# A change to a kernel

A Trainium2 kernel in raw Bass. Each change is traced through the code before it is run; then its result is given, and at the end why.

## The inputs

From the reference program:

~~~python
D_MODEL = 1024
BATCH = 1
SEQ = 256
DEPTH = 2
D_CONV = 256
CONV_WIDTH = 3
D_SSM = 256
SSM_GROUP = 16
N_SSM_GROUPS = D_SSM // SSM_GROUP
SSM_STATE = 64
DT_MIN = 1e-3
DT_MAX = 1e-1
N_Q_HEADS = 8
N_KV_HEADS = 2
HEAD_DIM = 64
D_ATTN = N_Q_HEADS * HEAD_DIM
D_KV = N_KV_HEADS * HEAD_DIM
WINDOW = 128
BLOCK = 128
N_BRANCH = 3
D_FF = 2816
ALPHA = (2 * DEPTH) ** 0.25
BETA = (8 * DEPTH) ** -0.25
LN_EPS = 1e-5
D_IN = 3 * D_CONV + D_SSM + D_ATTN + 2 * D_KV + N_BRANCH * D_MODEL
kernel_name = 'hybrid_gated_conv_s5_swa_macaron_deepnorm'
~~~

The reference program's inputs, by name, type and shape:

~~~text
x: float32 [1, 256, 1024]
ffn1_w_gate: float32 [2, 1024, 2816]
ffn1_w_up: float32 [2, 1024, 2816]
ffn1_w_down: float32 [2, 2816, 1024]
ln1_g: float32 [2, 1024]
ln1_b: float32 [2, 1024]
w_in: float32 [2, 1024, 4864]
conv_w: float32 [2, 3, 256]
conv_b: float32 [2, 256]
ssm_a_re: float32 [2, 16, 64]
ssm_a_im: float32 [2, 16, 64]
ssm_log_dt: float32 [2, 16]
ssm_b_re: float32 [2, 16, 64, 16]
ssm_b_im: float32 [2, 16, 64, 16]
ssm_c_re: float32 [2, 16, 16, 64]
ssm_c_im: float32 [2, 16, 16, 64]
ssm_d: float32 [2, 256]
ssm_w_glu: float32 [2, 256, 256]
attn_sinks: float32 [2, 8]
w_br_conv: float32 [2, 256, 1024]
w_br_ssm: float32 [2, 256, 1024]
w_br_attn: float32 [2, 512, 1024]
w_out: float32 [2, 1024, 1024]
ln2_g: float32 [2, 1024]
ln2_b: float32 [2, 1024]
ffn2_w_gate: float32 [2, 1024, 2816]
ffn2_w_up: float32 [2, 1024, 2816]
ffn2_w_down: float32 [2, 2816, 1024]
ln3_g: float32 [2, 1024]
ln3_b: float32 [2, 1024]
~~~

## The kernel

This version passes the check below. Parts that the changes do not touch are left out, as marked.

~~~python
import math
from contextlib import ExitStack
import concourse.bass as bass
from concourse import mybir
F32 = mybir.dt.float32
F32R = mybir.dt.float32r
BF16 = mybir.dt.bfloat16
ALU = mybir.AluOpType
ACT = mybir.ActivationFunctionType
AX = mybir.AxisListType
P = 128
DEPTH, D, SEQ, DFF = 2, 1024, 256, 2816
KC = D // P
NT = SEQ // P
# ... lines 15 to 17 left out
PAIRS = ((4, 5), (6, 7), (0, 1), (2, 3))
SLOTS = 3
CHUNK = 2048
# ... lines 21 to 24 left out
LAYER_CHUNKS = 2 * FFN_CHUNKS + MIX_CHUNKS
# ... lines 26 to 32 left out
OFF_B, OFF_C, OFF_H, OFF_U, OFF_Q, OFF_K, OFF_G = 0, 256, 512, 768, 1024, 1536, 1792
HD, HEADS = 64, 8
# ... lines 35 to 41 left out
DMAS = [1] * LAYER_CHUNKS
# ... lines 43 to 49 left out
LANDED = [16 * sum(DMAS[_j] for _j in range(_k % SLOTS, _k + 1, SLOTS)) for _k in range(LAYER_CHUNKS)]
LANDED_LAYER = [16 * sum(DMAS[_s::SLOTS]) for _s in range(SLOTS)]
N_LN = 96
ROW_ARE, ROW_AIM, ROW_DT, ROW_CW, ROW_CB, ROW_D, N_SMALL = 0, 16, 32, 48, 60, 64, 68
class Events:
    def __init__(self, sem, layer, before=0, unit=1):
        self.sem, self.layer, self.before, self.unit = sem, layer, before, unit
    def at(self, l, n):
        return l * (self.layer * self.unit) + (n + self.before) * self.unit
# ... lines 59 to 64 left out
def trunk(nc, x, ffn1_w_gate, ffn1_w_up, ffn1_w_down, ln1_g, ln1_b, w_in, conv_w, conv_b,
# ... lines 66 to 69 left out
    with ctx:
# ... lines 71 to 79 left out
        raw = [sb(f"raw{s}", [P, CHUNK]) for s in range(SLOTS)]
        w_hi = [sb(f"w_hi{s}", [P, CHUNK], F32R) for s in range(SLOTS)]
        w_lo = [sb(f"w_lo{s}", [P, CHUNK], F32R) for s in range(SLOTS)]
        xT = sb("xT", [P, KC, 2, SEQ], F32R)
        xtok = sb("xtok", [P, NT, D])
# ... lines 85 to 112 left out
        rot_c, rot_s, first_w_hi, first_w_lo = overlay(
# ... lines 114 to 120 left out
        zero_b, uT = overlay([("zero_b", [P, 512], BF16)], [("uT", [P, 2, SEQ], F32)])
# ... lines 122 to 125 left out
        small_rows = tp[:, 1].rearrange("p a t -> p (a t)")[0:N_SMALL, 0:P]
        dt_rows = tp[:, 1].rearrange("p a t -> p (a t)")[ROW_DT:ROW_DT + 16, P:P + 2]
        lnT = sb("lnT", [P, 6, DEPTH, KC])
        smallT = sb("smallT", [P, N_SMALL])
        sc, bnst, mv, veps, rstd = overlay(
            [("sc", [P, 7, STATE_TILES], F32)],
            [("bnst", [P, NT, 2, 6], F32), ("mv", [P, NT, 2], F32), ("veps", [P, NT], F32), ("rstd", [P, NT], F32)])
# ... lines 133 to 136 left out
        cb_cur = sb("cb_cur", [P, 2])
        d_cur = sb("d_cur", [P, 2])
        ident = sb("ident", [P, P])
        mhalf = sb("mhalf", [P, 1])
        warm = sb("warm", [P, 1])
        ps = ctx.enter_context(nc.psum_tensor("ps", [P, 8, 512], F32))
        hid_dram = nc.dram_tensor("hid_dram", (4, 32, 4, P), F32, kind="Internal").ap()
# ... lines 144 to 151 stand in the diff
        layer_landed = Events(sem("layer_landed"), 7, unit=16)
        glu_landed = Events(sem("glu_landed"), 1, unit=16)
        zeros_made = Events(sem("zeros_made"), 1)
        gb_landed = Events(sem("gb_landed"), 6, unit=16)
        consts_made = sem("consts_made")
        zero_made, ident_made = sem("zero_made"), sem("ident_made")
        rows_made, pro_tp, pro_small = (
            sem("rows_made"), sem("pro_tp"), sem("pro_small"))
        hi_made = Events(sem("hi_made"), LAYER_CHUNKS)
        lo_made = Events(sem("lo_made"), LAYER_CHUNKS, before=SLOTS)
        used = Events(sem("used"), LAYER_CHUNKS, before=SLOTS)
# ... lines 163 to 171 left out
        res_made = Events(sem("res_made"), 3 * NT)
        var_made = Events(sem("var_made"), 3 * NT)
        rstd_made = Events(sem("rstd_made"), 3 * NT)
        xn_made = Events(sem("xn_made"), 3 * 4)
        tp_made = Events(sem("tp_made"), 3 * NT, before=NT)
        tp_upper = Events(sem("tp_upper"), 3 * NT, before=NT)
        xTf_dve = Events(sem("xTf_dve"), 3 * 2)
        xTf_act = Events(sem("xTf_act"), 3 * 6)
        x_hi = Events(sem("x_hi"), 3 * 8, before=8)
        x_lo = Events(sem("x_lo"), 3 * 8, before=8)
# ... lines 182 to 184 left out
        second_hi, second_lo = Events(sem("second_hi"), 3, before=1), Events(sem("second_lo"), 3, before=1)
# ... lines 186 to 233 left out
        def cols(slot):
            return slot[:, :].rearrange("p (c n) -> p c n", c=KC)
        def wide(slot):
            return slot[:, :].rearrange("p (c n) -> p c n", c=2)
        def paired(slot):
            return slot[:, :].rearrange("p (c n) -> p c n", c=4)
        block = ctx.enter_context(nc.Block())
# ... lines 241 to 251 stand in the diff
                slot = k % SLOTS if slot is None else slot
                sp.wait_ge(lo_made.sem, lo_made.at(l, k - SLOTS + 1))
                sp.sem_inc(carried, 1)
                for dst, src in parts(raw[slot]):
                    sp.dma_start(dst, src).then_inc(landed[slot], 16)
            def at_layer(w, l):
                return w[bass.ds(l, 1)].rearrange("a r n -> (a r) n")
            def columns(w, l, c0):
                return lambda r: [(cols(r), at_layer(w, l).rearrange("(c p) n -> p c n", p=P)[:, :, bass.ds(c0, 256)])]
            def gate_up(w_gate, w_up, l, upper, c0):
                def parts(r):
                    for n, w in enumerate((w_gate, w_up)):
                        src = at_layer(w, l).rearrange("(c p) n -> p c n", p=P)
                        yield paired(r)[:, :, n * 256:n * 256 + 256], src[:, 4 * upper:4 * upper + 4, bass.ds(c0, 256)]
                return parts
            def rows(w, l, r0):
                return lambda r: [(wide(r), at_layer(w, l)[bass.ds(r0, 256)].rearrange("(c p) n -> p c n", p=P))]
            def load_norm(l, g, b):
                for n, v in enumerate((g, b)):
                    sp.dma_start(gb[:, n, :], v[bass.ds(l, 1)].to_broadcast([P, D])).then_inc(gb_landed.sem, 16)
            def turn_hidden(l, n):
                sp.wait_ge(blocks_made.sem, blocks_made.at(l, n))
                for a in range(4):
                    sp.dma_start(hid_dram.rearrange("g i a r -> a i g r")[a],
                                 hid_blocks[32 * a:32 * a + 32, :].rearrange("i (g r) -> i g r", g=4)
                                 ).then_inc(blocks_out.sem, 16)
                sp.wait_ge(blocks_out.sem, blocks_out.at(l, n))
                sp.dma_start(hid_turned, hid_dram.rearrange("g i a r -> (g i) (a r)")).then_inc(h_turned.sem, 16)
# ... lines 280 to 294 stand in the diff
                    load(l, k0 + i * 3 - 1, gate_up(w_gate, w_up, l, 1, i * 256), 2)
                    turn_hidden(l, f * (STEPS - 1) + i - 1)
                    load(l, k0 + i * 3, gate_up(w_gate, w_up, l, 0, i * 256), 0)
                    load(l, k0 + i * 3 + 1, rows(w_down, l, i * 256 - 256), 1)
                before_last()
                load(l, k0 + FFN_CHUNKS - 1, rows(w_down, l, DFF - 256))
                turn_hidden(l, (f + 1) * (STEPS - 1))
            def q_columns(l, a):
                def parts(r):
                    src = at_layer(w_in, l).rearrange("(c p) n -> p c n", p=P)
                    for m in range(2):
                        for hf in range(2):
                            c0, to = OFF_Q + (4 * hf + 2 * a + m) * HD, (2 * m + hf) * HD
# ... lines 308 to 318 left out
            def attn_columns(l, half):
                def parts(r):
                    n = slice(512 * half, 512 * half + 512)
                    for hf in range(2):
                        src = at_layer(w_br_attn, l)[hf * 256:hf * 256 + 256]
# ... lines 324 to 331 left out
            for l in range(DEPTH):
                def params():
                    if l:
                        sp.wait_ge(xn_made.sem, xn_made.at(l, 0))
# ... lines 336 to 343 left out
                    sp.dma_start(sinks[:, :], attn_sinks[bass.ds(l, 1)].to_broadcast([P, HEADS])).then_inc(small, 16)
                def norm1():
                    sp.wait_ge(x_made.sem, x_made.at(l, 1))
# ... lines 347 to 349 left out
                def vectors():
                    dma = sp.dma_start
                    dma(dt_rows[:, :], ssm_log_dt.rearrange("l (t g) -> (l t) g", g=2)).then_inc(small_landed, 16)
                    for row, v in ((ROW_ARE, ssm_a_re), (ROW_AIM, ssm_a_im)):
                        dma(small_rows[row:row + 16, :],
                            v.rearrange("l (t g) s -> (l t) (g s)", g=2)).then_inc(small_landed, 16)
                    dma(small_rows[ROW_CW:ROW_CW + 12, :],
                        conv_w.rearrange("l w (c p) -> (l w c) p", p=P)).then_inc(small_landed, 16)
                    for row, v in ((ROW_CB, conv_b), (ROW_D, ssm_d)):
                        dma(small_rows[row:row + 4, :], v.rearrange("l (c p) -> (l c) p", p=P)).then_inc(small_landed, 16)
                    for n, v in enumerate((ln1_g, ln1_b, ln2_g, ln2_b, ln3_g, ln3_b)):
                        dma(ln_rows[16 * n:16 * n + 16, :],
                            v.rearrange("l (c p) -> (l c) p", p=P)).then_inc(small_landed, 16)
# ... lines 363 to 367 left out
                for p in range(GATE_PAIRS):
                    load(l, MIX0 + PAIR0 + 2 * p, gate_pair(l, p, 1))
                    load(l, MIX0 + PAIR0 + 2 * p + 1, gate_pair(l, p, 0))
                    if p == 3:
                        sp.wait_ge(yc_made.sem, yc_made.at(l, 1))
# ... lines 373 to 379 left out
                def norm2():
                    sp.wait_ge(sum_made.sem, sum_made.at(l, 2))
                    load_norm(l, ln2_g, ln2_b)
                def norm3():
                    sp.wait_ge(x_made.sem, x_made.at(l, 3))
                    load_norm(l, ln3_g, ln3_b)
                load_ffn(l, 1, ffn2_w_gate, ffn2_w_up, ffn2_w_down, norm2, nothing, norm3)
            sp.wait_ge(out_made, 1)
            sp.dma_start(out[0, 0:P, :], xtok[:, 0, :]).then_inc(out_stored, 16)
            for h in range(2):
                part = slice(h * 512, h * 512 + 512)
                sp.wait_ge(out_made, 2 + h)
                sp.dma_start(out[0, P:2 * P, part], xtok[:, 1, part]).then_inc(out_stored, 16)
            sp.wait_ge(out_stored, 16 * 3)
        @block.tensor
        def _(pe):
            mm = nc.tensor.matmul
            def take(l, k):
                pe.wait_ge(lo_made.sem, lo_made.at(l, k + 1))
            def project(slot, bank):
# ... lines 400 to 407 left out
                last.then_inc(used.sem, 1)
            def by_token(t, c, hi, lo, o):
                h, w, tok = cols(hi)[:, c, :], cols(lo)[:, c, :], slice(t * P, t * P + P)
# ... lines 411 to 413 left out
            def gate_up(hi, lo, t, c, bank):
                h, w = paired(hi)[:, c % 4, :], paired(lo)[:, c % 4, :]
                o, tok = ps[:, bank, :], slice(t * P, t * P + P)
                mm(o, xT[:, c, 0, tok], h, start=c == UPPER_FIRST[0], stop=False, skip_group_check=True)
                mm(o, xT[:, c, 0, tok], w, start=False, stop=False, skip_group_check=True)
                return mm(o, xT[:, c, 1, tok], h, start=False, stop=c == UPPER_FIRST[-1], skip_group_check=True)
            def first_gate_up(l, norm, t, p):
                pe.wait_ge(x_lo.sem, x_lo.at(l, 8 * norm + 4 * t + p + 1))
                hi, lo = (first_w_hi, first_w_lo) if p < 2 else (w_hi[0], w_lo[0])
                for c in PAIRS[p]:
                    last = gate_up(hi, lo, t, c, t)
                if t and p % 2:
                    last.then_inc(used.sem, 1)
            def accumulate(slot, buf, start=False, stop=False, tiles=range(NT), halves=((0, 1),)):
                h, w = wide(w_hi[slot]), wide(w_lo[slot])
                for t in tiles:
                    for half in halves:
                        for c in range(2):
                            tok = slice(t * P, t * P + P)
                            for left, right, first in ((rows_hi, h, True), (rows_hi, w, False), (rows_lo, h, False)):
                                for n in half:
                                    last = mm(acc[:, t, n, :], left[:, buf, c, tok], right[:, c, n * 512:n * 512 + 512],
                                              start=start and first and c == 0,
                                              stop=stop and left is rows_lo and c == 1, skip_group_check=True)
                        if half == (0,):
                            last.then_inc(acc_done.sem, 1)
                return last
# ... lines 441 to 450 stand in the diff
                    if c == KC - 1:
                        last.then_inc(tp_upper.sem, 1)
                last.then_inc(tp_made.sem, 1)
            def gate_up_by_token(l, f, norm):
                k0 = FFN0[f]
                take(l, k0)
                first_gate_up(l, norm, 0, 0)
                first_gate_up(l, norm, 0, 1)
                pe.wait_ge(second_lo.sem, second_lo.at(l, 2 * f))
                first_gate_up(l, norm, 0, 2)
                transposes(l, norm, 1)
                take(l, k0 + 1)
                first_gate_up(l, norm, 0, 3)
                for p in range(4):
                    first_gate_up(l, norm, 1, p)
            def gate_up_of_input():
# ... lines 467 to 492 stand in the diff
                    gate_up_of_input()
                else:
                    gate_up_by_token(l, f, norm)
                def half(slot, upper):
                    for t in range(NT):
                        for c in range(4 * upper, 4 * upper + 4):
                            last = gate_up(w_hi[slot], w_lo[slot], t, c, 4 + t)
                        if t == 0:
                            first_tile = last
                    last.then_inc(used.sem, 1)
                    return first_tile
                def turn_hidden(n, t, bank):
                    pe.wait_ge(h_made.sem, h_made.at(l, n))
                    for m in range(2):
                        at = m * SEQ + t * P
                        last = nc.tensor.transpose(ps[:, bank, at:at + P], hid[:, m, t * P:t * P + P], ident[:, :])
                    last.then_inc(hT_done.sem, 1)
                def step(i):
                    pe.wait_ge(h_made.sem, h_made.at(l, s0 + i))
                    take(l, k0 + i * 3 - 1)
                    half(2, 1)
                    take(l, k0 + i * 3)
                    return half(0, 0)
# ... lines 516 to 528 stand in the diff
                accumulate(1, 0, start=True).then_inc(used.sem, 1)
                with pe.Fori(2, STEPS - 1) as i:
                    step(i)
                    down(i)
                    accumulate(1, 0).then_inc(used.sem, 1)
                step(STEPS - 1).then_inc(half_used.sem, 1)
                turn_hidden(s0 + STEPS, 0, 6)
# ... lines 536 to 538 left out
                take(l, k0 + FFN_CHUNKS - 1)
                pe.wait_ge(h_lo.sem, h_lo.at(l, s0 + STEPS))
                accumulate(2, 1, stop=True, tiles=(0,), halves=((0,), (1,))).then_inc(acc_done.sem, 1)
                accumulate(1, 0, tiles=(1,)).then_inc(used.sem, 1)
# ... lines 543 to 545 left out
                accumulate(2, 1, stop=True, tiles=(1,), halves=((1,),)).then_inc(used.sem, 1)
            for l in range(DEPTH):
                ffn(l, 0, -1, lambda: transposes(l, 0, 0))
                def first_products(t, p):
                    pe.wait_ge(x_lo.sem, x_lo.at(l, 4 * t + p + 1))
# ... lines 551 to 553 left out
                    if t and p % 2:
                        last.then_inc(used.sem, 1)
# ... lines 556 to 578 left out
                def gate_by_token():
                    take(l, MIX0 + GT)
                    pe.wait_ge(proj_read.sem, proj_read.at(l, GT - 1))
                    slot = (MIX0 + GT) % SLOTS
# ... lines 583 to 585 left out
                    last.then_inc(used.sem, 1)
                def gates_upper(p):
                    take(l, MIX0 + PAIR0 + 2 * p)
                    slot = (MIX0 + PAIR0 + 2 * p) % SLOTS
# ... lines 590 to 593 left out
                    last.then_inc(used.sem, 1)
                def gates_lower(p):
                    take(l, MIX0 + PAIR0 + 2 * p + 1)
                    slot = (MIX0 + PAIR0 + 2 * p + 1) % SLOTS
                    for t in range(NT):
                        for c in range(4):
                            last = gate_up(w_hi[slot], w_lo[slot], t, c, 5 - t)
                        last.then_inc((used if t else tile_done).sem, 1)
# ... lines 602 to 621 left out
                def transpose_probs(S, parts, g0):
                    for g in range(parts):
                        b = (6, 7, 0, 1, 2, 3)[g0 + g]
                        for n in range(4):
                            i = 4 * g + n
                            src = S[:, i // 2, (i % 2) * P:(i % 2) * P + P] if parts == 4 else S[:, i, :]
# ... lines 628 to 697 left out
                def branch(half, y, kc, yc, bank, slot):
                    h, w = paired(w_hi[slot]), paired(w_lo[slot])
                    for t in range(NT):
                        o, tok = ps[:, bank + t, :], slice(t * P, t * P + P)
# ... lines 702 to 707 left out
                def attention(half):
# ... lines 709 to 714 left out
                    branch(half, y_attn, range(4), 0, 2, (MIX0 + ATTN[half]) % SLOTS).then_inc(used.sem, 1)
# ... lines 716 to 723 left out
                def states_out(half):
# ... lines 725 to 729 left out
                    branch(half, y_cs, range(2, 4), 2, 4, (MIX0 + CONV_SSM[half]) % SLOTS).then_inc(used.sem, 1)
# ... lines 731 to 753 left out
                output(0).then_inc(used.sem, 1)
                output(1, (0,))
                turn_sums(1)
                output(1, (1,)).then_inc(used.sem, 1)
                output(2, (0,))
                output(3, (0,), ((0,), (1,))).then_inc(acc_done.sem, 1)
                output(2, (1,)).then_inc(used.sem, 1)
                output(3, (1,), ((0,),))
                transposes(l, 1, 0)
                output(3, (1,), ((1,),)).then_inc(used.sem, 1)
                ffn(l, 1, 1, lambda: transposes(l, 2, 0) if l < DEPTH - 1 else None)
        @block.scalar
        def _(sc_):
            act_ = nc.scalar.activation
            def split(l, k, slot=None, land=None, after=None):
                s = k % SLOTS if slot is None else slot
                n = LANDED[k] if land is None else land
                sc_.wait_ge(landed[s], l * LANDED_LAYER[s] + n)
                sc_.wait_ge(used.sem, used.at(l, (k - SLOTS if after is None else after) + 1))
                nc.scalar.copy(w_hi[s][:, :], raw[s][:, :]).then_inc(hi_made.sem, 1)
            def split_halves(l, stage):
                k = K0[stage] + 1
                sc_.wait_ge(landed[1], l * LANDED_LAYER[1] + LANDED[k])
                sc_.wait_ge(used.sem, used.at(l, k - 1 - SLOTS + 1))
                for n, made in ((slice(0, CHUNK // 2), second_hi), (slice(CHUNK // 2, CHUNK), hi_made)):
                    nc.scalar.copy(w_hi[0][:, n], raw[1][:, n]).then_inc(made.sem, 1)
            def split_first(l, stage):
                sc_.wait_ge(landed[0], l * LANDED_LAYER[0] + LANDED[K0[stage]])
                hi = kv_w_hi if stage == 1 else first_w_hi
                nc.scalar.copy(hi[:, :], raw[0][:, :]).then_inc(hi_made.sem, 1)
# ... lines 784 to 791 left out
            def last_hidden_hi(l, n, t, bank):
                sc_.wait_ge(hT_done.sem, hT_done.at(l, n))
                tok = slice(t * P, t * P + P)
                nc.scalar.copy(rows_hi[:, 1, :, tok], ps[:, bank, :].rearrange("p (m t) -> p m t", m=2)[:, :, tok]
                               ).then_inc(h_hi.sem, 1)
            def discretise(l):
                sc_.wait_ge(in_made.sem, in_made.at(l, 1))
                act_(sc[:, 0, :], in_cur[:, 2, :], ACT.Exp).then_inc(state_act.sem, 1)
                sc_.wait_ge(state_dve.sem, state_dve.at(l, 1))
                act_(st_cur[:, 0], sc[:, 1, :], ACT.Exp).then_inc(state_act.sem, 1)
                sc_.wait_ge(state_dve.sem, state_dve.at(l, 2))
                act_(st_cur[:, 2], sc[:, 2, :], ACT.Sin).then_inc(state_act.sem, 1)
                act_(sc[:, 3, :], sc[:, 2, :], ACT.Sin, scale=0.5).then_inc(state_act.sem, 1)
            def ffn(l, f, ahead):
# ... lines 806 to 812 stand in the diff
                    split(l, k0 + i * 3 + 1, 1, LANDED[k0 + 1] + i * 16)
                    hidden_hi(l, b0 + i)
                    split(l, k0 + i * 3 + 2, 2, LANDED[k0 + 2] + i * 32)
                    silu(l, s0 + i + 1, pair(k0 + i * 3))
                    split(l, k0 + i * 3 + 3, 0, LANDED[k0] + i * 32 + 32)
                step(1)
# ... lines 819 to 822 left out
                split(l, k0 + FFN_CHUNKS - 2)
                hidden_hi(l, b0 + STEPS - 1)
                split(l, k0 + FFN_CHUNKS - 1)
# ... lines 826 to 830 left out
            def x_split(ks, t):
                tok = slice(t * P, t * P + P)
                nc.scalar.copy(xT[:, ks, 0, tok], xTf[:, ks, tok]).then_inc(x_hi.sem, 1)
            def norm(l, norm_):
# ... lines 835 to 842 left out
                sc_.wait_ge(tp_upper.sem, tp_upper.at(l, norm_ * NT + 1))
                evacuate(0, 0, 1)
                evacuate(0, 1, 2)
                sc_.wait_ge(tp_made.sem, tp_made.at(l, norm_ * NT + 1))
                evacuate(0, 2, 3)
                evacuate(0, 3, 4)
                sc_.wait_ge(tp_upper.sem, tp_upper.at(l, norm_ * NT + 2))
                evacuate(1, 0, 5)
                evacuate(1, 1, 6)
                for p in (2, 3):
                    sc_.wait_ge(xTf_dve.sem, xTf_dve.at(l, norm_ * 2 + p - 1))
                    x_split(slice(PAIRS[p][0], PAIRS[p][1] + 1), 1)
            def turn_input():
# ... lines 856 to 876 stand in the diff
                ffn(l, 0, lambda: split_first(l, 1))
                split_halves(l, 1)
                norm(l, 0)
                def bank(k):
                    return ps[:, 4 + k % 2, :]
                def read(k, dst):
                    sc_.wait_ge(used.sem, used.at(l, MIX0 + k + 1))
                    nc.scalar.copy(dst, bank(k).rearrange("p (m t) -> p m t", m=2)).then_inc(proj_read.sem, 1)
                def gate_first(k, src, dst):
                    sc_.wait_ge(used.sem, used.at(l, MIX0 + k + 1))
                    act_(dst, src, ACT.Sigmoid).then_inc(proj_read.sem, 1)
                def gate(p, t):
                    if t:
                        sc_.wait_ge(used.sem, used.at(l, MIX0 + PAIR0 + 2 * p + 2))
                    else:
                        sc_.wait_ge(tile_done.sem, tile_done.at(l, p + 1))
                    act_(gates[:, p + 1, t, :], ps[:, 5 - t, :], ACT.Sigmoid).then_inc(proj_read.sem, 1)
# ... lines 894 to 919 left out
                sc_.wait_ge(used.sem, used.at(l, MIX0 + GS + 1))
# ... lines 921 to 923 left out
                nc.scalar.copy(vz[:, :, 1, HD:P], kv[:, :, P + HD:2 * P]).then_inc(proj_read.sem, 1)
# ... lines 925 to 938 left out
                nc.scalar.copy(kz[HD:P, 1, :], ps[HD:P, 0, 0:SEQ]).then_inc(kz_made.sem, 1)
# ... lines 940 to 956 left out
                act_(esink[:, :, :], esink[:, :, :], ACT.Exp).then_inc(exp_made.sem, 1)
# ... lines 958 to 984 left out
                nc.scalar.copy(y_cs[:, 0:2, 0, :], cv_h[:, :, :]).then_inc(yc_hi.sem, 1)
# ... lines 986 to 992 left out
                act_(sw[:, 0, 0], td[:, 0], ACT.Gelu_apprx_tanh).then_inc(gelu_made.sem, 1)
# ... lines 994 to 996 left out
                act_(td[:, 0], ps[:, 0, :].rearrange("p (m t) -> p m t", m=2), ACT.Sigmoid).then_inc(glu_sig.sem, 1)
                sc_.wait_ge(ys_made.sem, ys_made.at(l, 1))
                nc.scalar.copy(y_cs[:, 2:4, 0, :], td[:, 1]).then_inc(ys_hi.sem, 1)
                split(l, MIX0 + 21)
                def sum_hi_(j):
                    sc_.wait_ge(sT_done.sem, sT_done.at(l, j + 1))
                    if j >= 2:
                        sc_.wait_ge(used.sem, used.at(l, MIX0 + OUT[j - 2] + 1))
# ... lines 1005 to 1024 left out
        def _(pool):
            links = Chain()
            tt, memset = nc.gpsimd.tensor_tensor, nc.gpsimd.memset
            memset(zero_b[:, :], 0.0).then_inc(zero_made, 1)
            memset(ident[:, :], 0.0).then_inc(pool_chain, 1)
# ... lines 1030 to 1042 left out
            def deviations(l, norm_):
                for t in range(NT):
                    pool.wait_ge(var_made.sem, var_made.at(l, norm_ * NT + t + 1))
                    tt(rstd[:, t:t + 1], veps[:, t:t + 1], mhalf[:, :], ALU.pow).then_inc(rstd_made.sem, 1)
            for l in range(DEPTH):
                pool.wait_ge(cur_made.sem, cur_made.at(l, 1))
                n = 1
                while n < SEQ:
                    k = min(STATE_TILES, 512 // n)
                    for t in range(0, STATE_TILES, k):
# ... lines 1053 to 1062 left out
                        tt(rot_c[:, tl, n:2 * n], t0, t1, ALU.subtract).then_inc(pool_chain, 1)
# ... lines 1064 to 1071 left out
                pool.sem_inc(rot_made.sem, 1)
# ... lines 1073 to 1078 left out
        def _(dve):
            links = Chain()
            tt, ts, stt = nc.vector.tensor_tensor, nc.vector.tensor_scalar, nc.vector.scalar_tensor_tensor
            copy = nc.vector.tensor_copy
            def f32(t):
                return t.bitcast(F32)
            def rest(l, k, slot=None):
                s = k % SLOTS if slot is None else slot
                dve.wait_ge(hi_made.sem, hi_made.at(l, k + 1))
                tt(w_lo[s][:, :], raw[s][:, :], f32(w_hi[s][:, :]), ALU.subtract).then_inc(lo_made.sem, 1)
            def rest_halves(l, stage):
                k = K0[stage] + 1
                def half(lower):
                    if lower:
                        dve.wait_ge(hi_made.sem, hi_made.at(l, k + 1))
                    else:
                        dve.wait_ge(second_hi.sem, second_hi.at(l, stage))
                    n, made = (slice(CHUNK // 2, CHUNK), lo_made) if lower else (slice(0, CHUNK // 2), second_lo)
                    tt(w_lo[0][:, n], raw[1][:, n], f32(w_hi[0][:, n]), ALU.subtract).then_inc(made.sem, 1)
                return half
            def rest_first(l, stage, between=None):
                dve.wait_ge(hi_made.sem, hi_made.at(l, K0[stage] + 1))
# ... lines 1101 to 1105 left out
                last.then_inc(lo_made.sem, 1)
# ... lines 1107 to 1112 left out
            def blocks_turned(l, n):
                dve.wait_ge(h_made.sem, h_made.at(l, n))
                nc.vector.transpose(hid_blocks.rearrange("p (g b j) -> p g b j", g=4, b=4),
                                    hid[:, :, :].rearrange("p m (t g j) -> p g (m t) j", t=NT, g=4)
                                    ).then_inc(blocks_made.sem, 1)
            def hidden_lo(l, n):
                dve.wait_ge(h_hi.sem, h_hi.at(l, n))
                tt(rows_lo[:, 0].rearrange("p m (t a j) -> p (m t) a j", t=NT, a=4), hid_by_row,
                   f32(rows_hi[:, 0]).rearrange("p m (t a j) -> p (m t) a j", t=NT, a=4), ALU.subtract
                   ).then_inc(h_lo.sem, 1)
            def last_hidden_lo(l, n, t, bank):
                dve.wait_ge(h_hi.sem, h_hi.at(l, n))
                tok = slice(t * P, t * P + P)
                tt(rows_lo[:, 1, :, tok], ps[:, bank, :].rearrange("p (m t) -> p m t", m=2)[:, :, tok],
# ... lines 1127 to 1135 stand in the diff
                    hidden_lo(l, s0 + i)
                    rest(l, k0 + i * 3 + 2, 2)
                    hidden(l, s0 + 1 + i)
                    blocks_turned(l, s0 + 1 + i)
                    rest(l, k0 + i * 3 + 3, 0)
                step(1)
                if early:
# ... lines 1143 to 1157 left out
            def x_rest(l, norm_, t, p):
                dve.wait_ge(x_hi.sem, x_hi.at(l, norm_ * 8 + 4 * t + p + 1))
                ks, tok = slice(PAIRS[p][0], PAIRS[p][1] + 1), slice(t * P, t * P + P)
                tt(xT[:, ks, 1, tok], xTf[:, ks, tok], f32(xT[:, ks, 0, tok]), ALU.subtract).then_inc(x_lo.sem, 1)
            def norm(l, norm_, k, scale, second=None, final=False, gap=None):
# ... lines 1163 to 1168 left out
                def deviation(t):
                    dve.wait_ge(dve_chain, links.next())
                    dve.sem_inc(carried, 1)
# ... lines 1172 to 1174 left out
                def normalise(t, at):
                    dve.wait_ge(rstd_made.sem, rstd_made.at(l, norm_ * NT + t + 1))
                    ts(xtok[:, t, at], xtok[:, t, at], mv[:, t, 0:1], rstd[:, t:t + 1], ALU.subtract, ALU.mult
                       ).then_inc(xn_made.sem, 1)
                def centred(t):
# ... lines 1180 to 1182 left out
                    dve.wait_ge(rstd_made.sem, rstd_made.at(l, norm_ * NT + t + 1))
# ... lines 1184 to 1186 left out
                def residual_stats(t, h, wait, between=None):
# ... lines 1188 to 1191 left out
                    if h:
                        dve.wait_ge(res_made.sem, res_made.at(l, norm_ * NT + t + 1))
# ... lines 1194 to 1197 left out
                def last_used():
                    dve.wait_ge(used.sem, used.at(l, k + 1))
# ... lines 1200 to 1242 left out
                if final:
                    centred(1)
                    finished(1, slice(0, D // 2))
                    finished(1, slice(D // 2, D))
            def turned(l, norm_):
                dve.wait_ge(tp_made.sem, tp_made.at(l, norm_ * NT + 2))
                for p in (2, 3):
                    for c in PAIRS[p]:
                        last = ts(xTf[:, c, P:2 * P], ps[:, 4, c * P:c * P + P],
                                  ln_cur[:, 2 * (norm_ % 3), c:c + 1], ln_cur[:, 2 * (norm_ % 3) + 1, c:c + 1],
                                  ALU.mult, ALU.add)
                    last.then_inc(xTf_dve.sem, 1)
                    x_rest(l, norm_, 1, p - 2)
# ... lines 1256 to 1280 stand in the diff
                copy(smallT[:, :], ps[:, 7, P:P + N_SMALL]).then_inc(pro_small, 1)
                dve.wait_ge(pro_small, 1)
            def scaled_back(l, norm_):
                dve.wait_ge(gb_landed.sem, gb_landed.at(l, 2 * norm_ + 2))
                dve.wait_ge(tp_made.sem, tp_made.at(l, norm_ * NT + NT))
                gain, shift = (gb[:, n, :].rearrange("p (o d) -> p o d", o=1).to_broadcast([P, NT, D]) for n in (0, 1))
                tt(xtok[:, :, :], xtok[:, :, :], gain, ALU.mult).then_inc(dve_chain, 1)
                dve.wait_ge(dve_chain, links.next())
                tt(xtok[:, :, :], xtok[:, :, :], shift, ALU.add).then_inc(x_made.sem, 1)
# ... lines 1290 to 1300 stand in the diff
                    copy(ln_cur[:, :, :], lnT[:, :, bass.ds(l, 1), :].rearrange("p n a c -> p n (a c)"))
                    copy(cw_cur[:, :, :].rearrange("p w c -> p (w c)"), smallT[:, bass.ds(l * 6 + ROW_CW, 6)])
                    copy(cb_cur[:, :], smallT[:, bass.ds(l * 2 + ROW_CB, 2)])
                    copy(d_cur[:, :], smallT[:, bass.ds(l * 2 + ROW_D, 2)])
                    states = smallT[:, 0:ROW_CW].rearrange("p (n l t) -> p n l t", n=3, l=DEPTH)
                    copy(in_cur[:, :, :], states[:, :, bass.ds(l, 1), :].rearrange("p n a t -> p n (a t)")
                         ).then_inc(in_made.sem, 1)
                def discretise():
# ... lines 1309 to 1318 left out
                    dve.wait_ge(dve_chain, after(ts(sc[:, 5, :], sc[:, 5, :], ROUND, None, ALU.subtract)))
# ... lines 1320 to 1331 left out
                    copy(rot_s[:, :, 0], sin).then_inc(cur_made.sem, 1)
                    tt(sc[:, 6, :], mag, sin, ALU.mult)
                    dve.wait_ge(dve_chain, after(tt(sc[:, 5, :], mag, cos, ALU.mult)))
                    dve.wait_ge(dve_chain, after(ts(sc[:, 5, :], sc[:, 5, :], 1.0, None, ALU.subtract)))
# ... lines 1336 to 1360 left out
                def early():
                    currents()
                    if not l:
                        dve.sem_inc(x_made.sem, 1)
# ... lines 1365 to 1376 left out
                def turn_in(q):
# ... lines 1378 to 1386 left out
                    tt(sw[:, q % 2, 1], td[:, :, 1, :], tp[:, :, 0, :], ALU.subtract).then_inc(dve_chain, 1)
# ... lines 1388 to 1400 left out
                def scaled_scores(S, n, bank, keys):
# ... lines 1402 to 1404 left out
                    src = ps[:, bank:bank + HEADS * k // 512, :].rearrange("p b (h k) -> p (b h) k", k=k)
                    stt(S[:, :, :], src, HD ** -0.5, band, ALU.mult, ALU.add).then_inc(s_made.sem, 1)
                def attn_rest(n, blk):
                    dve.wait_ge(ya_hi.sem, ya_hi.at(l, n))
                    tok = slice(blk * P, blk * P + P)
                    tt(y_attn[:, :, 1, tok], ps[:, 3, :].rearrange("p (m q) -> p m q", m=4),
                       f32(y_attn[:, :, 0, tok]), ALU.subtract).then_inc(ya_lo.sem, 1)
# ... lines 1412 to 1417 left out
                def chunk_done(k):
                    return used.sem, used.at(l, MIX0 + k + 1)
# ... lines 1420 to 1422 left out
                def sum_rest(j):
                    dve.wait_ge(sum_hi.sem, sum_hi.at(l, j + 1))
                    bank = (0, 1, 6, 7)[j]
                    tt(rows_lo[:, j % 2], ps[:, bank, :].rearrange("p (m t) -> p m t", m=2), f32(rows_hi[:, j % 2]),
                       ALU.subtract).then_inc(sum_lo.sem, 1)
# ... lines 1428 to 1488 left out
                tt(y_cs[:, 0:2, 1, :], cv_h[:, :, :], f32(y_cs[:, 0:2, 0, :]), ALU.subtract).then_inc(yc_lo.sem, 1)
# ... lines 1490 to 1500 left out
                tt(y_cs[:, 2:4, 1, :], td[:, 1], f32(y_cs[:, 2:4, 0, :]), ALU.subtract).then_inc(ys_lo.sem, 1)
# ... lines 1502 to 1553 left out
~~~

## The check

Each version is built for the chip and then run in the instruction-level simulator with its race detector on. The run must end, and the outputs must be finite and agree with the reference within bounds. A version can fail by a data race, a semaphore race, a deadlock, NaN or inf, wrong values, a read of memory that it has not written, or a refusal by the build. The simulator fills memory that was never written with NaN and refuses most reads of bytes that still belong to an earlier tile.

## Change 1, to the kernel above

~~~diff
--- before.py
+++ after.py
@@ -144,8 +144,10 @@
         acc = ps[:, 0:4, :].rearrange("p (t h) n -> p t h n", t=NT)
         def sem(name):
             return ctx.enter_context(nc.semaphore(name))
-        x_landed = [sem(f"x_landed{t}") for t in range(NT)]
-        first_landed = [sem(f"first_landed{c}") for c in range(2)]
+        x_upper = [sem(f"x_upper{t}") for t in range(NT)]
+        x_lower = sem("x_lower")
+        first_landed, second_landed = sem("first_landed"), sem("second_landed")
+        third_hi, third_lo = sem("third_hi"), sem("third_lo")
         first_hi, first_lo = sem("first_hi"), sem("first_lo")
         small_landed, out_stored = sem("small_landed"), sem("out_stored")
         landed = [sem(f"landed{s}") for s in range(SLOTS)]
@@ -241,11 +243,15 @@
         @block.sync
         def _(sp):
             first = [w[0].rearrange("(c p) n -> p c n", p=P) for w in (ffn1_w_gate, ffn1_w_up)]
-            sp.dma_start(xtok[:, 0, :], x[0, 0:P, :]).then_inc(x_landed[0], 16)
-            for c in range(2):
-                for n in range(2):
-                    sp.dma_start(paired(raw[0])[:, c, n * 256:n * 256 + 256], first[n][:, 4 + c, 0:256]
-                                 ).then_inc(first_landed[c], 16)
+            def first_columns_of(c0, n, slot):
+                for i in range(2):
+                    yield (paired(raw[slot])[:, c0 % 4:c0 % 4 + n, i * 256:i * 256 + 256], first[i][:, c0:c0 + n, 0:256])
+            def load_upper(t):
+                sp.dma_start(xtok[:, t, D // 2:D], x[0, t * P:t * P + P, D // 2:D]).then_inc(x_upper[t], 16)
+            load_upper(0)
+            for dst, src in first_columns_of(4, 2, 0):
+                sp.dma_start(dst, src).then_inc(first_landed, 16)
+            load_upper(1)
             sp.sem_inc(lo_made.sem, SLOTS)
             sp.sem_inc(used.sem, SLOTS)
             def load(l, k, parts, slot=None):
@@ -280,15 +286,18 @@
             def load_ffn(l, f, w_gate, w_up, w_down, after_two, after_step, before_last):
                 k0 = FFN0[f]
                 if l == 0 and f == 0:
-                    load(l, k0, lambda r: [(paired(r)[:, 2:4, n * 256:n * 256 + 256], first[n][:, 6:8, 0:256])
-                                           for n in range(2)])
-                    sp.dma_start(xtok[:, 1, :], x[0, P:2 * P, :]).then_inc(x_landed[1], 16)
+                    load(l, k0, lambda r: first_columns_of(6, 2, 0))
+                    sp.dma_start(xtok[:, :, 0:D // 2], x[0].rearrange("(t p) d -> p t d", p=P)[:, :, 0:D // 2]
+                                 ).then_inc(x_lower, 16)
+                    for dst, src in first_columns_of(0, 2, 1):
+                        sp.dma_start(dst, src).then_inc(second_landed, 16)
+                    load(l, k0 + 1, lambda r: first_columns_of(2, 2, 1))
                 else:
                     load(l, k0, gate_up(w_gate, w_up, l, 1, 0))
-                load(l, k0 + 1, gate_up(w_gate, w_up, l, 0, 0))
+                    load(l, k0 + 1, gate_up(w_gate, w_up, l, 0, 0))
                 load(l, k0 + 2, gate_up(w_gate, w_up, l, 1, 256))
+                load(l, k0 + 3, gate_up(w_gate, w_up, l, 0, 256))
                 after_two()
-                load(l, k0 + 3, gate_up(w_gate, w_up, l, 0, 256))
                 load(l, k0 + 4, rows(w_down, l, 0))
                 after_step()
                 with sp.Fori(2, STEPS) as i:
@@ -441,10 +450,7 @@
             def transposes(l, norm, t):
                 b = 6 - 2 * t
                 for c in UPPER_FIRST:
-                    if l == 0 and norm < 0:
-                        if c == 4:
-                            pe.wait_ge(x_landed[t], 16)
-                    elif c % 4 == 0:
+                    if c % 4 == 0:
                         pe.wait_ge(xn_made.sem, xn_made.at(l, norm * 4 + 2 * t + (1 if c else 2)))
                     last = nc.tensor.transpose(ps[:, b + c // 4, (c % 4) * P:(c % 4) * P + P],
                                                xtok[:, t, c * P:c * P + P], ident[:, :])
@@ -467,26 +473,56 @@
                 def zeros(n):
                     for _ in range(n):
                         mm(ps[:, 1, :], zero_b[:, 0:P], zero_b[:, :], start=True, stop=True, skip_group_check=True)
+                def turn(t, upper):
+                    for c in range(4):
+                        k = 4 * upper + c
+                        last = nc.tensor.transpose(ps[:, 6 - 2 * t + upper, c * P:c * P + P],
+                                                   xtok[:, t, k * P:k * P + P], ident[:, :])
+                    last.then_inc((tp_upper if upper else tp_made).sem, 1)
                 pe.wait_ge(zero_made, 1)
-                zeros(8)
+                zeros(6)
                 pe.wait_ge(ident_made, 1)
-                transposes(0, -1, 0)
-                zeros(9)
-                pe.wait_ge(x_lo.sem, x_lo.at(0, -8 + 1))
-                for c in PAIRS[0]:
+                pe.wait_ge(x_upper[0], 16)
+                turn(0, 1)
+                zeros(3)
+                pe.wait_ge(x_upper[1], 16)
+                turn(1, 1)
+                zeros(2)
+                pe.wait_ge(x_lo.sem, 2)
+                for c in (4, 5):
                     pe.wait_ge(first_lo, c - 3)
                     gate_up(first_w_hi, first_w_lo, 0, c, 0)
-                transposes(0, -1, 1)
-                take(0, 0)
-                first_gate_up(0, -1, 0, 1)
-                first_gate_up(0, -1, 1, 0)
-                first_gate_up(0, -1, 1, 1)
+                pe.wait_ge(x_lo.sem, 4)
+                for c in (4, 5):
+                    gate_up(first_w_hi, first_w_lo, 1, c, 1)
+                pe.wait_ge(x_lower, 16)
+                turn(0, 0)
+                turn(1, 0)
+                pe.wait_ge(first_lo, 3)
+                for c in (6, 7):
+                    if c == 7:
+                        take(0, 0)
+                    for t in range(NT):
+                        last = gate_up(first_w_hi, first_w_lo, t, c, t)
+                last.then_inc(used.sem, 1)
                 pe.wait_ge(second_lo.sem, second_lo.at(0, 0))
-                first_gate_up(0, -1, 0, 2)
-                take(0, 1)
-                first_gate_up(0, -1, 0, 3)
-                first_gate_up(0, -1, 1, 2)
-                first_gate_up(0, -1, 1, 3)
+                for upper in range(2):
+                    if upper:
+                        take(0, 1)
+                    for t in range(NT):
+                        pe.wait_ge(x_lo.sem, 6 + 2 * t)
+                        for c in (2 * upper, 2 * upper + 1):
+                            last = gate_up(w_hi[0], w_lo[0], t, c, t)
+                last.then_inc(used.sem, 1)
+            def third_of_input():
+                pe.wait_ge(third_lo, 1)
+                for part in range(2):
+                    if part:
+                        take(0, 2)
+                    for t in range(NT):
+                        for c in (4 + 2 * part, 5 + 2 * part):
+                            last = gate_up(w_hi[2], w_lo[2], t, c, 4 + t)
+                last.then_inc(used.sem, 1)
             def ffn(l, f, norm, turn):
                 k0, s0 = FFN0[f], f * (STEPS + 1)
                 if l == 0 and f == 0:
@@ -516,13 +552,15 @@
                 def down(i):
                     take(l, k0 + i * 3 + 1)
                     pe.wait_ge(h_lo.sem, h_lo.at(l, s0 + i))
-                take(l, k0 + 2)
-                half(2, 1)
                 if l == 0 and f == 0:
+                    third_of_input()
                     pe.wait_ge(rows_made, 1)
                     nc.tensor.transpose(ps[:, 7, 0:N_LN], ln_rows, ident[0:N_LN, 0:N_LN])
                     nc.tensor.transpose(ps[:, 7, P:P + N_SMALL], small_rows, ident[0:N_SMALL, 0:N_SMALL]
                                         ).then_inc(pro_tp, 1)
+                else:
+                    take(l, k0 + 2)
+                    half(2, 1)
                 take(l, k0 + 3)
                 half(0, 0)
                 down(1)
@@ -806,7 +844,12 @@
                 k0, s0, b0 = FFN0[f], f * (STEPS + 1), f * (STEPS - 1)
                 def pair(k):
                     return used.sem, used.at(l, k + 1)
-                split(l, k0 + 2)
+                if l == 0 and f == 0:
+                    sc_.wait_ge(landed[2], LANDED[2])
+                    nc.scalar.copy(w_hi[2][:, 0:CHUNK // 2], raw[2][:, 0:CHUNK // 2]).then_inc(third_hi, 1)
+                    nc.scalar.copy(w_hi[2][:, CHUNK // 2:CHUNK], raw[2][:, CHUNK // 2:CHUNK]).then_inc(hi_made.sem, 1)
+                else:
+                    split(l, k0 + 2)
                 silu(l, s0 + 1, pair(k0 + 1), 0)
                 split(l, k0 + 3)
                 def step(i):
@@ -856,21 +899,24 @@
                 def cast(t, upper):
                     made = tp_upper if upper else tp_made
                     ks, tok = (slice(4, KC) if upper else slice(0, 4)), slice(t * P, t * P + P)
-                    sc_.wait_ge(made.sem, made.at(0, t - NT + 1))
+                    sc_.wait_ge(made.sem, t + 1)
                     nc.scalar.copy(xT[:, ks, 0, tok], ps[:, 6 - 2 * t + upper, :].rearrange("p (c n) -> p c n", c=4)
                                    ).then_inc(x_hi.sem, 2)
                 sc_.wait_ge(zero_made, 1)
-                nc.scalar.copy(warm[:, :], zero_b[:, 0:1])
+                act_(warm[:, :], zero_b[:, 0:1], ACT.Silu)
                 cast(0, 1)
+                sc_.wait_ge(first_landed, 32)
                 for c in range(2):
-                    sc_.wait_ge(first_landed[c], 32)
                     nc.scalar.copy(paired(first_w_hi)[:, c, :], paired(raw[0])[:, c, :]).then_inc(first_hi, 1)
+                cast(1, 1)
                 sc_.wait_ge(landed[0], LANDED[0])
                 nc.scalar.copy(paired(first_w_hi)[:, 2:4, :], paired(raw[0])[:, 2:4, :]).then_inc(hi_made.sem, 1)
                 cast(0, 0)
-                cast(1, 1)
                 cast(1, 0)
-                split_halves(0, 0)
+                sc_.wait_ge(second_landed, 32)
+                nc.scalar.copy(w_hi[0][:, 0:CHUNK // 2], raw[1][:, 0:CHUNK // 2]).then_inc(second_hi.sem, 1)
+                sc_.wait_ge(landed[1], LANDED[1])
+                nc.scalar.copy(w_hi[0][:, CHUNK // 2:CHUNK], raw[1][:, CHUNK // 2:CHUNK]).then_inc(hi_made.sem, 1)
             for l in range(DEPTH):
                 if l == 0:
                     turn_input()
@@ -1127,9 +1173,14 @@
                    f32(rows_hi[:, 1, :, tok]), ALU.subtract).then_inc(h_lo.sem, 1)
             def ffn(l, f, early=None, late=None, second_step=None):
                 k0, s0 = FFN0[f], f * (STEPS + 1)
-                rest(l, k0 + 2)
+                if l == 0 and f == 0:
+                    third_of_input()
+                else:
+                    rest(l, k0 + 2)
                 hidden(l, s0 + 1, 0)
                 blocks_turned(l, s0 + 1)
+                if l == 0 and f == 0:
+                    rows_of_vectors()
                 rest(l, k0 + 3)
                 def step(i):
                     rest(l, k0 + i * 3 + 1, 1)
@@ -1256,25 +1307,38 @@
                 x_rest(l, norm_, 1, 2)
                 x_rest(l, norm_, 1, 3)
             def turn_input():
-                def low(t, upper):
+                def low(t, upper, n):
                     ks, tok = (slice(4, KC) if upper else slice(0, 4)), slice(t * P, t * P + P)
-                    dve.wait_ge(x_hi.sem, x_hi.at(0, 4 * t - (6 if upper else 4)))
+                    dve.wait_ge(x_hi.sem, n)
                     tt(xT[:, ks, 1, tok], ps[:, 6 - 2 * t + upper, :].rearrange("p (c n) -> p c n", c=4),
                        f32(xT[:, ks, 0, tok]), ALU.subtract).then_inc(x_lo.sem, 2)
-                low(0, 1)
+                def low_first(c):
+                    return tt(paired(first_w_lo)[:, c, :], paired(raw[0])[:, c, :], f32(paired(first_w_hi)[:, c, :]),
+                              ALU.subtract)
+                low(0, 1, 2)
                 for c in range(2):
                     dve.wait_ge(first_hi, c + 1)
-                    tt(paired(first_w_lo)[:, c, :], paired(raw[0])[:, c, :], f32(paired(first_w_hi)[:, c, :]), ALU.subtract
-                       ).then_inc(first_lo, 1)
+                    low_first(c).then_inc(first_lo, 1)
+                low(1, 1, 4)
                 dve.wait_ge(hi_made.sem, hi_made.at(0, 1))
-                tt(paired(first_w_lo)[:, 2:4, :], paired(raw[0])[:, 2:4, :], f32(paired(first_w_hi)[:, 2:4, :]), ALU.subtract
-                   ).then_inc(lo_made.sem, 1)
-                low(0, 0)
-                low(1, 1)
-                low(1, 0)
+                low_first(2).then_inc(first_lo, 1)
+                low_first(3).then_inc(lo_made.sem, 1)
+                low(0, 0, 6)
+                low(1, 0, 8)
                 second = rest_halves(0, 0)
                 second(0)
                 second(1)
+            def third_of_input():
+                for n, made, then in ((slice(0, CHUNK // 2), (third_hi, 1), third_lo),
+                                      (slice(CHUNK // 2, CHUNK), (hi_made.sem, hi_made.at(0, 3)), lo_made.sem)):
+                    dve.wait_ge(*made)
+                    tt(w_lo[2][:, n], raw[2][:, n], f32(w_hi[2][:, n]), ALU.subtract).then_inc(then, 1)
+            def rows_of_vectors():
+                dve.wait_ge(small_landed, 16 * 12)
+                for g in range(2):
+                    last = copy(small_rows[ROW_DT:ROW_DT + 16, g * HD:g * HD + HD],
+                                dt_rows[:, g:g + 1].to_broadcast([16, HD]))
+                last.then_inc(rows_made, 1)
             def vectors():
                 dve.wait_ge(pro_tp, 1)
                 copy(lnT[:, :, :, :].rearrange("p n l c -> p (n l c)"), ps[:, 7, 0:N_LN])
@@ -1290,11 +1354,6 @@
             for l in range(DEPTH):
                 if l == 0:
                     turn_input()
-                    dve.wait_ge(small_landed, 16 * 12)
-                    for g in range(2):
-                        last = copy(small_rows[ROW_DT:ROW_DT + 16, g * HD:g * HD + HD],
-                                    dt_rows[:, g:g + 1].to_broadcast([16, HD]))
-                    last.then_inc(rows_made, 1)
                 def currents():
                     if l == 0:
                         vectors()
~~~

### Trace

**Step 1. Hunks in order.**
- Semaphores: `x_upper[0..1]`, `x_lower`, `first_landed`, `second_landed`, `third_hi`, `third_lo` replace `x_landed[]` and `first_landed[]`.
- SP start: x arrives as upper halves per token tile. First weights go through `first_columns_of`.
- `load_ffn`: x lower halves go to `x_lower`, chunk 1 of the first FFN is split over `second_landed` and `landed[1]`, and `load(k0 + 3)` moves ahead of `after_two()` for every FFN.
- PE `transposes`: the input case is removed.
- PE `gate_up_of_input` is rewritten (banks 0, 1, 4 to 7), and `third_of_input` is added.
- PE `ffn`: the third chunk is special for l=0, f=0.
- ACT `ffn`: chunk 2 is split in halves with `third_hi`.
- ACT `turn_input`: casts reordered, `warm` by Silu, chunk 1 halves written out.
- DVE `ffn`, `turn_input`: matching order. `rows_of_vectors` moves behind `blocks_turned`.

**Step 2. DMA destinations and counts.** `first_columns_of(4, 2, 0)` writes raw[0] blocks 0:2 and `(6, 2, 0)` blocks 2:4. `(0, 2, 1)` and `(2, 2, 1)` fill raw[1] blocks 0:2 and 2:4. Each side is [128, 2, 256], two DMAs per call. `first_landed` and `second_landed` thus reach 32, the value awaited. `landed[0]` and `landed[1]` still receive two DMAs from `load`, matching the two that `gate_up` and the old lambda gave, so LANDED need not change. The x lower DMA has both sides [128, 2, 512], with partitions in dim 0. Upper and lower halves together cover xtok.

**Step 3. SP waits.** `load(0, k)` waits `lo_made` at k - 2 + 3 = k + 1. SP adds 3 first, so k = 0, 1, 2 pass at once. k = 3 needs 4, which is DVE's `low_first(3)`. DVE reaches that after `low(0,1)`, the two first blocks, `low(1,1)` and `hi_made` 1. Those need `x_upper`, `first_landed` and `landed[0]`, all issued by SP before it blocks. No cycle arises.

**Step 4. Does `load(k0 + 3)` before `after_two()` deadlock in a later FFN?** For f=1, `norm2` fills gb, which `scaled_back` awaits. That function also waits `tp_made.at(l, norm_ * NT + NT)`, the second tile's transposes. PE does those in `gate_up_by_token` after `take(l, k0)`, hence after `lo_made` for chunk k0, which is exactly what the moved load requires. What settles it is DVE's own order: it raises that `lo_made` before it reaches `scaled_back`, so SP can always get past the load before anyone is held by gb. For l=1, f=0, if `params` is what stands there, its `xn_made.at(1, 0)` = 12 is reached in the previous norm. The `after_two` argument of the first FFN is in lines left out. Raw[0] is free at that point, since DVE's increment comes behind ACT's `hi_made`.

**Step 5. ACT and DVE order in `turn_input`.** ACT `cast` order is (0,1), (1,1), (0,0), (1,0), giving `x_hi` 2, 4, 6, 8. DVE `low` uses the same order with waits 2, 4, 6, 8. `tp_upper` and `tp_made` each get two increments, t=0 then t=1, so `t + 1` names the right one. Totals 2, 2, 8, 8 equal the `before` values of these Events, so later norms are not shifted. ACT's `first_hi` 1, 2 pairs with DVE's `c + 1`. `hi_made` 1 covers blocks 2:4, and `low_first(2)` and `(3)` follow it.

**Step 6. PE's input products.** For t=0, c=4 and 5 wait `x_lo` 2 and `first_lo` 1, 2. For t=1 `x_lo` 4. For c=6 `first_lo` 3 proves block 2, and c=7 has `take(0, 0)`, `lo_made` 4, for block 3. Lower columns wait `second_lo.at(0,0)` = 1 (c=0, 1), then `take(0, 1)` = 5 (c=2, 3), with `x_lo` 6 for t=0 and 8 for t=1. ACT fills w_hi[0] first half with c=0, 1 and second half with c=2, 3, which agrees with `c % 4`. Each bank's order is 4, 5, 6, 7, 0, 1, 2, 3: start only on 4 and stop on 3, if UPPER_FIRST is that list, as its name and PAIRS suggest. Interleaving t only alternates banks 0 and 1, so no `first_mm` clears another open group.

**Step 7. PSUM banks.** Turn (0,1) uses bank 7, (1,1) 5, (0,0) 6, (1,0) 4. Zeros go to bank 1 and precede its products on the same queue; the PSUM page gives program-order completion for matmuls. Could PE write bank 4 or 5 in `third_of_input` while ACT or DVE reads x there? PE has waited `x_lo` 8, the last `low`, itself behind the last cast, so both banks are drained. Bank 7 for the parameter rows is drained likewise. ACT reads a bank before DVE does, through `x_hi`, so those two never meet in one bank.

**Step 8. Third chunk.** ACT: half to `third_hi`, half to `hi_made` 3. DVE waits 1 and `hi_made.at(0, 3)` = 3, then raises `third_lo` and `lo_made` to 6. PE waits `third_lo` 1, reads blocks 0, 1 for c=4, 5, then `take(0, 2)` = 6 for blocks 2, 3. Banks 4 and 5 start at c=4, and `half(0, 0)` finishes them. Slot 2 had no earlier user, so dropping the `used` wait loses nothing.

**Step 9. `used`.** Initial 3, then +1 after c=7, +1 after c=3, +1 after the third chunk, one per chunk as before. `split(l, k0 + 3)` overwrites w_hi[0], holding chunk 1, though its own wait names chunk 0. The preceding `silu` carries `pair(k0 + 1)`, `used.at(0, 2)` = 5, given by the last product on w_hi[0]. ACT's order then closes it, provided the left-out body of `silu` waits on that pair, as its argument says.

**Step 10. Does the moved `rows_of_vectors` close a cycle?** PE waits `rows_made` after the third chunk. DVE gives it after `hidden` and `blocks_turned`. `hidden` depends on silu, which needs `used` 5, already given by PE. `third_of_input` on DVE needs `landed[2]`, issued early. `small_landed` 192 needs SP past lo_made 4, or 5 if the vectors stand in `after_step`, and DVE passed both in `turn_input`. Nothing waits on PE beyond its own block. The rows live in tp; the earlier version already held live rows there while `hidden` could run, because PE's read was not ordered before it. A new overlap does not appear in the printed lines.

**Step 11. xtok and operands.** PE waits `x_upper[t]` or `x_lower` before each turn, and DVE's later residual access follows through `tp_*` and `x_hi`. `act_(warm, zero_b[:, 0:1], ACT.Silu)` reads memory behind `zero_made`; ScalarE takes SBUF bf16 and the scalar page lists Silu. Whether the hidden `silu` uses the same function is in lines left out. Three more semaphores matter little. The new DVE subtractions read PSUM with at most one tensor input.

**Step 12. Weighing.** No count, bank or order disagrees. The riskiest access is the write of banks 4 and 5 by `third_of_input`, closed by `pe.wait_ge(x_lo.sem, 6 + 2 * t)` at t=1. Next is the moved load, closed by DVE's order, which raises `lo_made` for chunk k0 before `scaled_back`. The remaining doubt lies in left-out lines. The forecast is a pass.

Verdict before the run: it passes the check (chance of passing: 88 in 100).

### Result

The version passed the check. It also gave the right result on a Trainium2 chip.

## Why change 1 passed

A near version failed with a semaphore race:

~~~text
SemaphoreRace: Activation (I-4227) increments semaphore 144:x_hi from 4 to 8 and is not ordered after DVE (I-5437)'s wait for it >= 3, which can be met by Activation (I-4220) (incremented it to 3) and also by this update: on hardware the wait may pass after either.
~~~

From that version to this one:

~~~diff
--- before.py
+++ after.py
@@ -489,9 +489,9 @@
                 turn(1, 1)
                 zeros(2)
-                pe.wait_ge(x_lo.sem, 1)
+                pe.wait_ge(x_lo.sem, 2)
                 for c in (4, 5):
                     pe.wait_ge(first_lo, c - 3)
                     gate_up(first_w_hi, first_w_lo, 0, c, 0)
-                pe.wait_ge(x_lo.sem, 2)
+                pe.wait_ge(x_lo.sem, 4)
                 for c in (4, 5):
                     gate_up(first_w_hi, first_w_lo, 1, c, 1)
@@ -511,5 +511,5 @@
                         take(0, 1)
                     for t in range(NT):
-                        pe.wait_ge(x_lo.sem, 3 + t)
+                        pe.wait_ge(x_lo.sem, 6 + 2 * t)
                         for c in (2 * upper, 2 * upper + 1):
                             last = gate_up(w_hi[0], w_lo[0], t, c, t)
@@ -902,5 +902,5 @@
                     sc_.wait_ge(made.sem, t + 1)
                     nc.scalar.copy(xT[:, ks, 0, tok], ps[:, 6 - 2 * t + upper, :].rearrange("p (c n) -> p c n", c=4)
-                                   ).then_inc(x_hi.sem, 1)
+                                   ).then_inc(x_hi.sem, 2)
                 sc_.wait_ge(zero_made, 1)
                 act_(warm[:, :], zero_b[:, 0:1], ACT.Silu)
@@ -918,5 +918,4 @@
                 sc_.wait_ge(landed[1], LANDED[1])
                 nc.scalar.copy(w_hi[0][:, CHUNK // 2:CHUNK], raw[1][:, CHUNK // 2:CHUNK]).then_inc(hi_made.sem, 1)
-                sc_.sem_inc(x_hi.sem, 4)
             for l in range(DEPTH):
                 if l == 0:
@@ -1313,19 +1312,18 @@
                     dve.wait_ge(x_hi.sem, n)
                     tt(xT[:, ks, 1, tok], ps[:, 6 - 2 * t + upper, :].rearrange("p (c n) -> p c n", c=4),
-                       f32(xT[:, ks, 0, tok]), ALU.subtract).then_inc(x_lo.sem, 1)
+                       f32(xT[:, ks, 0, tok]), ALU.subtract).then_inc(x_lo.sem, 2)
                 def low_first(c):
                     return tt(paired(first_w_lo)[:, c, :], paired(raw[0])[:, c, :], f32(paired(first_w_hi)[:, c, :]),
                               ALU.subtract)
-                low(0, 1, 1)
+                low(0, 1, 2)
                 for c in range(2):
                     dve.wait_ge(first_hi, c + 1)
                     low_first(c).then_inc(first_lo, 1)
-                low(1, 1, 2)
+                low(1, 1, 4)
                 dve.wait_ge(hi_made.sem, hi_made.at(0, 1))
                 low_first(2).then_inc(first_lo, 1)
                 low_first(3).then_inc(lo_made.sem, 1)
-                low(0, 0, 3)
-                low(1, 0, 4)
-                dve.sem_inc(x_lo.sem, 4)
+                low(0, 0, 6)
+                low(1, 0, 8)
                 second = rest_halves(0, 0)
                 second(0)
~~~

The most breakable place is the `x_hi` and `x_lo` handoff in `turn_input`. Four ScalarE casts must supply the 8 counts fixed by `before=8`, while DVE waits on intermediate values.

Here each cast carries `).then_inc(x_hi.sem, 2)`. The counts become 2, 4, 6, 8, and `low(0, 0, 6)` can be met only by completion of the third cast. `x_lo` is built the same way, and PE waits for 2, 4, then `6 + 2 * t`.

The near version gave each cast 1 and ended with `sc_.sem_inc(x_hi.sem, 4)`. Its message names that kind of update, "from 4 to 8", against DVE's wait for >= 3, which is `low(0, 0, 3)`. The third cast (I-4220, to 3) is the intended source. After the casts, only DMA waits and copies stood before the top-up, and none of these waits for DVE's `low(0, 0, 3)`.

The deciding rule, that a wait must not be meetable by a second increment ordered neither after the wait nor after the increments it counted, is the one the message applies. The PSUM skill page adds that a sequencer instruction waits only for earlier work to be dispatched, so such an increment can fire while a cast is in flight. On a chip DVE could then likely subtract against an unfinished `xT` (not run). `dve.sem_inc(x_lo.sem, 4)` had the same form towards PE; no message names it.

The trace in hindsight. The forecast was right. Step 5 decided it: `x_hi` goes 2, 4, 6, 8, both totals match `before=8`, and the waits match cast for cast. It did not say that every one of these increments is attached to the producing copy or subtraction, the property whose absence made the near version race; the riskiest access named in step 12 lay elsewhere. Steps 4, 6, 9, 10 and 11 leaned on left-out lines: the first FFN's `after_two`, `UPPER_FIRST`, the body of `silu`, where the vectors load, and the other users of `tp`. The pass shows no fault the check could find in these; the chip's right result is evidence for the run made there, not for every schedule.

To carry over. When fewer, larger instructions must keep a semaphore's old total, check that the extra counts ride on the producing instructions and not on a trailing `sem_inc` that an earlier intermediate wait could also accept.
